# A change to a kernel

A Trainium2 kernel in raw Bass. Each change is traced through the code before it is run; then its result is given, and at the end why.

## The inputs

From the reference program:

~~~python
D_MODEL = 1024
BATCH = 1
SEQ = 512
DEPTH = 2
DEC_BATCH = 1
DEC_SEQ = 32
PAST_LEN = 1024
CHUNK = 64
Q_BLOCK = 128
MLA_HEADS = 8
MLA_D_NOPE = 64
MLA_D_ROPE = 32
MLA_D_V = 64
MLA_Q_RANK = 256
MLA_KV_RANK = 256
MLA_SCALE = (MLA_D_NOPE + MLA_D_ROPE) ** -0.5
ROPE_THETA = 10000.0
MASK_VALUE = -1e30
HG_HEADS = 4
HG_DK = 128
HG_DV = 128
LB_TINY = 1e-30
CM_CHUNK = 128
CM_GROUPS = 4
CM_WIDTH = 512
CM_GROUP_DIM = CM_WIDTH // CM_GROUPS
D_FF = -(-8 * D_MODEL // (3 * 256)) * 256
ALPHA = (2 * DEPTH) ** 0.25
BETA = (8 * DEPTH) ** -0.25
EPS = 1e-5
SPLIT_SIZES = (MLA_Q_RANK, MLA_KV_RANK, MLA_D_ROPE,
               HG_HEADS * HG_DK, HG_HEADS * HG_DK, HG_HEADS * HG_DV, HG_HEADS * HG_DV,
               CM_WIDTH, CM_WIDTH, D_MODEL, D_MODEL, D_MODEL)
D_IN = sum(SPLIT_SIZES)
kernel_name = "hybrid_mla_hgrn2_chunkmlp_stream_step"
~~~

The reference program's inputs, by name, type and shape:

~~~text
x_prompt: float32 [1, 512, 1024]
x_sample: float32 [1, 32, 1024]
cache_mla_ckv: float32 [2, 1, 1024, 256]
cache_mla_krope: float32 [2, 1, 1024, 32]
state_hgrn: float32 [2, 1, 4, 128, 128]
emb_ln_g: float32 [1024]
emb_ln_b: float32 [1024]
w_in: float32 [2, 1024, 6688]
q_norm_g: float32 [2, 256]
w_uq: float32 [2, 256, 768]
w_uk: float32 [2, 256, 8, 64]
kv_norm_g: float32 [2, 256]
w_uv: float32 [2, 256, 8, 64]
hg_lb: float32 [2, 512]
hg_norm_g: float32 [2, 4, 128]
cm_ln_g: float32 [2, 512]
cm_ln_b: float32 [2, 512]
cm_ws: float32 [2, 4, 128, 128]
cm_bs: float32 [2, 4, 128]
w_pa: float32 [2, 512, 1024]
w_pb: float32 [2, 512, 1024]
w_pc: float32 [2, 512, 1024]
w_o: float32 [2, 1024, 1024]
ln1_g: float32 [2, 1024]
ln1_b: float32 [2, 1024]
w_up: float32 [2, 1024, 5632]
w_down: float32 [2, 2816, 1024]
ln2_g: float32 [2, 1024]
ln2_b: float32 [2, 1024]
~~~

## The kernel

This version passes the check below. Parts that the changes do not touch are left out, as marked.

~~~python
from contextlib import ExitStack
import itertools
import numpy as np
import concourse.bass as bass
from concourse import mybir
F32 = mybir.dt.float32
F32R = mybir.dt.float32r
BF16 = mybir.dt.bfloat16
U8 = mybir.dt.uint8
ALU = mybir.AluOpType
ACT = mybir.ActivationFunctionType
AX = mybir.AxisListType
P = 128
DEPTH, D = 2, 1024
NP, NS = 512, 32
T = NP + NS
HALF = T // 2
PAST = 1024
KD = D // P
QR, KVR, ROPE, NOPE, HEADS, DV = 256, 256, 32, 64, 8, 64
QD = NOPE + ROPE
SCALE = QD ** -0.5
MASKED = -1e30
HH, CW, FF = 4, 512, 2816
KF = FF // P
# ... lines 26 to 28 left out
POOL_LO = (1, 3, 5)
LEVELS = [1, 2, 4, 8, 16, 32, 64]
C_CKV, C_KR, C_HQ = QR, QR + KVR, QR + KVR + ROPE
C_HF, C_HI, C_HG, C_CU, C_CV, C_GATE = (C_HQ + 512 * i for i in range(1, 7))
# ... lines 33 to 35 left out
U_UV, U_MB, U_MA, U_WO, U_UP, U_DN, UNITS = 46, 48, 68, 84, 92, 136, 160
# ... lines 37 to 51 left out
def merge_b_order(engine):
# ... lines 53 to 70 left out
    for r in range(4):
        rows_at = {}
# ... lines 73 to 80 left out
            tensor(rows_at[i], "rows", e)
# ... lines 82 to 175 left out
def host_constants():
    i = np.arange(P)
    ident = np.eye(P, dtype=np.float32)
    upper = (i[:, None] <= i[None, :]).astype(np.float32)
    rows = np.zeros((2, 4, T), np.float32)
# ... lines 181 to 198 left out
def program(nc, A, OUT, ctx):
    def sb(name, shape, dt=F32):
        return ctx.enter_context(nc.sbuf_tensor(name, shape, dt))
    xgh, xgl = sb("xh", [P, KD, T + 2], F32R), sb("xl", [P, KD, T + 2], F32R)
# ... lines 203 to 206 left out
    cst = sb("cst", [P, 2 * P + T + 1])
    levelmask = sb("levelmask", [P, len(LEVELS), P], U8)
    ones = sb("ones", [P, 3, P])
    vecs, vcol = sb("vecs", [64, P]), sb("vcol", [P, 64])
    pvec, pcol, lbcol, lbl = sb("pvec", [32, P]), sb("pcol", [P, 32]), sb("lbcol", [P, 4, DEPTH, HH]), sb("lbl", [P, 2, HH])
    tmp, gs = sb("tmp", [P, T]), sb("gs", [P, 2, T])
    small = sb("small", [P, 160])
    ident, upper = cst[:, 0:P], cst[:, P:2 * P]
    rot, late = cst[:, 2 * P:2 * P + T], cst[:, 2 * P + T:2 * P + T + 1]
    ones_d, ones_kv, ones_v = ones[:, 0, :], ones[:, 1, :], ones[:, 2, :]
    V_QG, V_KVG, V_HGG, V_L1G, V_L1B, V_L2G, V_L2B, NV = 0, 2, 4, 8, 16, 24, 32, 40
    V_AG, V_AB = NV, NV + KD
# ... lines 219 to 225 left out
    TOKENS = (0, P, 2 * P, 3 * P, T - P)
# ... lines 227 to 234 left out
    sq = at_off("sq", 115328, [P, 4, T])
    hh, hl = at_off("hh", 17408, [P, KF, T], F32R), at_off("hl", 65280, [P, KF, T], F32R)
    ysum = at_off("ysum", 113152, [P, T])
# ... lines 238 to 248 left out
    S = at_off("S", 101376, [P, 2, HH, P])
# ... lines 250 to 273 left out
    yout = at_off("yout", 17408, [P, 5, D])
    maskin = at_off("maskin", 40000, [P, len(LEVELS), P])
    acc = [ctx.enter_context(nc.psum_tensor(f"acc{i}", [P, 1024], F32)) for i in range(2)]
    ring = ctx.enter_context(nc.psum_tensor("ring", [P, 2048], F32))
    bank = [ring[:, 512 * i:512 * i + 512] for i in range(4)]
    PER = {
# ... lines 280 to 316 left out
    def S_(name):
        if name not in sem:
            sem[name] = ctx.enter_context(nc.semaphore(name))
        return sem[name]
# ... lines 321 to 329 left out
        return S_(name), (16 if name in DMA_SEMS else 1)
    def at(name, layer, k):
        assert k + BEFORE.get(name, 0) > 0 or isinstance(layer, int) and layer > 0, name
        return S_(name), layer * PER[name] + (k + BEFORE.get(name, 0))
    def x_split(layer, k):
        which, k = k // KD, k % KD
# ... lines 336 to 339 left out
    tile_at, group_at = {}, {}
    TILES = 152
    PER["tile_free0"], PER["tile_free1"] = (TILES + 1) // 2, TILES // 2
    GROUPS = PER["group_ready"]
# ... lines 344 to 371 left out
    def tile_freed(name, layer, i=0, per=0):
        t = tile_at[name]
        return at(f"tile_free{t % 2}", layer, t // 2 + 1 + (per // 2) * i)
    def tile_free(name, times=1):
        return inc(f"tile_free{tile_at[name] % 2}", times)
    def group_ready(name, layer):
        return at("group_ready", layer, group_at[name] + 1)
    def group_freed(name, layer):
        g = group_at[name]
        return at(f"group_free{g % 4}", layer, g // 4 + 1)
    def group_free(name):
# ... lines 383 to 394 stand in the diff
        eng.sem_inc(S_(f"{name}_passed"), 1)
    def later_halves(ap, v):
        return ap.rearrange("p (b s m) -> p b s m", s=2, m=LEVELS[v - 1])[:, :, 1, :]
    w_in = A["w_in"].rearrange("l (k p) c -> l p k c", p=P)
    w_gate = A["w_in"][:, :, C_GATE:C_GATE + 3 * D].rearrange("l (k p) (g o c) -> l g o p k c", p=P, g=3, c=P)
    w_pa, w_pb, w_pc, w_o = (A[n].rearrange("l (k p) (o c) -> l o p k c", p=P, c=P) for n in ("w_pa", "w_pb", "w_pc", "w_o"))
    w_up = A["w_up"].rearrange("l (k p) (g f c) -> l g f p k c", p=P, g=2, c=P)
    w_dn = A["w_down"].rearrange("l (k p) (o c) -> l o p k c", p=P, c=P)
    w_uq = A["w_uq"].rearrange("l (k p) (r c) -> l r p k c", p=P, c=2 * QD)
    w_uk = A["w_uk"].rearrange("l (k p) (r h) n -> l r p k (h n)", p=P, h=2)
    w_uv = A["w_uv"].rearrange("l (k p) h v -> l k p (h v)", p=P)
    def raw3(n, k, c, start=0):
        return raw[n % RAW][:, start:start + k * c].rearrange("p (k c) -> p k c", c=c)
# ... lines 408 to 410 left out
    def _(sp):
        def load(l, n, dst, src, i=0, per=0, first=True):
            if first:
                sp.wait_ge(*at("w_lo", l, max(n - RAW + 1, 0) + per * i))
                passed(sp, "sp")
            sp.dma_start(dst, src).then_inc(S_(f"load{n % RAW}"), 16)
        for c in (0, 2):
            sp.dma_start(xin[:, c, :], x_tiles[c]).then_inc(S_(f"xin{c}_load"), 16)
        sp.dma_start(xin[96:128, 4, :], A["x_sample"].rearrange("b t d -> (b t) d")).then_inc(S_("xin4_load"), 16)
        sp.wait_ge(S_("xin3_load"), 16)
        sp.dma_start(raw3(0, 2, 512), w_in[0, :, 0:2, C_CV:C_CV + 512]).then_inc(S_("load0"), 16)
        sp.dma_start(raw3(1, 2, 512), w_in[0, :, 2:4, C_CV:C_CV + 512]).then_inc(S_("load1"), 16)
        for l in layers():
# ... lines 424 to 453 left out
            for n in range(U_MA, U_WO):
                c, part = unit_ma(n)
                if part == 0:
                    load(l, n, raw3(n, KD, P), w_gate[l, 0, c])
                else:
                    load(l, n, raw3(n, 4, P), w_pa[l, c])
            with sp.Fori(0, 2) as i:
                for j in range(4):
                    load(l, U_WO + j, raw3(U_WO + j, KD, P), w_o[l, 4 * i + j], i, 4)
            with sp.Fori(0, KF // 2) as i:
                for j in range(4):
                    load(l, U_UP + j, raw3(U_UP + j, KD, P), w_up[l, j % 2, 2 * i + j // 2], i, 4)
            for c in range(8):
# ... lines 467 to 486 stand in the diff
        ntile = [0]
        def group(name, layer, pro=False):
            g = ngroup[0]
            ngroup[0] += 1
            group_at[name] = g
            if not (pro and g < 4):
                if pro:
                    pe.wait_ge(S_(f"group_free{g % 4}"), g // 4)
                else:
                    pe.wait_ge(*at(f"group_free{g % 4}", layer, g // 4))
            return bank[g % 4]
        def tile(name, layer, i=0, per=0):
            t = ntile[0]
            ntile[0] += 1
            tile_at[name] = t
            pe.wait_ge(*at(f"tile_free{t % 2}", layer, t // 2 + (per // 2) * i))
            return acc[t % 2]
        def unit_ready(layer, n, i=0, per=0):
# ... lines 505 to 512 left out
        def wide(dst, n, ks, hi, lo, k0=0, start=True, stop=True, kw=P, off=0, col=0, ready=None):
# ... lines 514 to 525 left out
        def token_major(layer, first, name):
            dsts = None
            for n in range(4):
# ... lines 529 to 532 left out
                for c in range(5):
                    t0 = c * P if c < 4 else T - P
# ... lines 535 to 562 left out
        ngroup[0] = 0
# ... lines 564 to 587 left out
        def tree_level(layer, v):
# ... lines 589 to 593 left out
            for c in range(5 if v <= 5 else 4):
                g = group(f"tree{v}_{c}", layer)
                w, t0, q0 = (P, c * P, c * P) if c < 4 else (NS, T - P, NP)
# ... lines 597 to 615 left out
        def keys_to_rows(layer, c):
# ... lines 617 to 619 left out
            t0 = c * P if c < 4 else T - P
# ... lines 621 to 650 left out
        def hgrn_sums(layer, c):
            g = group(f"hn{c}", layer)
            pe.wait_ge(*at("h_sq", layer, c + 1))
            t0 = TOKENS[c]
# ... lines 655 to 682 left out
        def latents_to_rows(layer):
            pe.wait_ge(*at("lat_done", layer, 1))
            for c in range(5):
                t0 = c * P if c < 4 else T - P
# ... lines 687 to 693 left out
            for c in range(5):
                t0 = c * P if c < 4 else T - P
# ... lines 696 to 766 left out
        def sample_scores(layer, e):
# ... lines 768 to 772 left out
            for c in range(3):
                g = group(f"ss{e}{c}", layer)
                n = 512 if c < 2 else NS
                ks = slice(512 * c, 512 * c + n)
# ... lines 777 to 810 left out
        def first_norm_squares(layer):
            group("sums0", layer)
            squares = group("squares0", layer)
# ... lines 814 to 816 left out
        def first_norm_sums(layer):
            sums = gbank("sums0")
# ... lines 819 to 822 left out
        def first_norm_last_squares(layer):
            squares = gbank("squares0")
            pe.wait_ge(*at("ln_sq", layer, KD))
# ... lines 826 to 828 left out
        def first_norm_mean(layer, b):
            g = group(f"mean0{b}", layer)
            pe.matmul(g[:, 0:HALF], ones_d, ysum[:, b * HALF:(b + 1) * HALF], start=True, stop=True).then_inc(*inc("group_ready"))
        def first_norm_rstd(layer):
# ... lines 833 to 837 left out
            spread(rest, 0, 79, NS).then_inc(*inc("group_ready"))
        def layer_norm(layer, which):
            sums, squares = group(f"sums{which}", layer), group(f"squares{which}", layer)
            pe.wait_ge(*at("sq_sum", layer, 6 * (which + 1)))
            for c, t0 in enumerate(TOKENS):
                pe.matmul(squares[:, c:c + 1], sq[:, 0, t0:t0 + P], ones_d[:, 0:1], start=c == 0, stop=False, skip_group_check=True)
            pe.wait_ge(*at("res_s", layer, 8 * (which + 1)))
            for c, t0 in enumerate(TOKENS):
                last = pe.matmul(sums[:, c:c + 1], ysum[:, t0:t0 + P], ones_d[:, 0:1], start=c == 0, stop=True, skip_group_check=True)
            last.then_inc(*inc("group_ready"))
            pe.wait_ge(*at("ln_sq", layer, KD * (which + 1)))
            for c, t0 in enumerate(TOKENS):
                last = pe.matmul(squares[:, c:c + 1], sq[:, 3, t0:t0 + P], ones_d[:, 0:1], start=False, stop=True, skip_group_check=True)
            last.then_inc(*inc("group_ready"))
            dst = tile("mean1", layer)
            for b in range(2):
                last = pe.matmul(dst[:, b * 512:b * 512 + HALF], ones_d, ysum[:, b * HALF:(b + 1) * HALF], start=True, stop=True)
            last.then_inc(*inc("ln_stat"))
# ... lines 856 to 861 stand in the diff
            ngroup[0] = ntile[0] = 0
            token_major(l, U_CV, "cv")
            for k in range(4):
                proj(l, U_CU + k, f"cu{k}")
                if k == 0:
                    vector_columns(l)
                if k == 1:
# ... lines 869 to 1016 left out
            t0 = ntile[0]
# ... lines 1018 to 1039 left out
            with pe.Fori(1, KF // 2) as i:
                for j in range(4):
# ... lines 1042 to 1045 left out
                    last.then_inc(*inc("w_used", KF // 2 - 1))
            ntile[0] = t0 + 2 * KF
            for c in range(8):
                for j, (k0, kn) in enumerate(DOWN):
                    n = U_DN + 3 * c + j
                    unit_ready(l, n)
                    if j == 0:
                        dst = tile(f"dn{c}", l)
                    if c == 0:
                        pe.wait_ge(*at("h_lo", l, k0 + kn))
# ... lines 1056 to 1088 stand in the diff
            return act.activation(dst, src, ACT.Copy)
        def loaded(l, n, i=0, per=0):
            act.wait_ge(S_(f"load{n % RAW}"), l * PER[f"load{n % RAW}"] + (LOAD_AT[n] + 4 * per * i))
        def slot_free(l, n, i=0, per=0):
            act.wait_ge(*at("w_used", l, max(n - 1, 0) + per * i))
        def hi_part(l, n, i=0, per=0, times=1, width=SLOT):
            loaded(l, n, i, per)
# ... lines 1096 to 1139 left out
        def gate(l, name, n, k):
# ... lines 1141 to 1143 left out
            act.activation(two(gs[:, k % 2, :]), tile_view(tile_at[f"g{name}{k}"]), ACT.Sigmoid).then_inc(*tile_free(f"g{name}{k}"))
        def early_mean(l, which):
            for b in range(2):
                act.wait_ge(*group_ready(f"early{which}{b}", l))
                copy((gs[:, 0, :] if which else tmp[:, :])[:, b * HALF:(b + 1) * HALF], gbank(f"early{which}{b}")[:, 0:HALF]).then_inc(*group_free(f"early{which}{b}"))
        def square(l, which, k):
            act.wait_ge(*at("ln_centered", l, 7 * which + k + 1))
            if k > 2:
                act.wait_ge(*at("sq_sum", l, 6 * which + k - 2))
            act.activation(sq[:, 1 + (k - 1) % 2 if k else 0, :], y[:, k, :], ACT.Square).then_inc(*inc("ln_sq"))
        def gained_hi(k):
            act.activation(xh[:, k, :], y[:, k, :], ACT.Identity, scale=vcol[:, V_L1G + k:V_L1G + k + 1]).then_inc(*inc("xu_hi"))
        def gain_columns(l):
            copy(xgh[:, :, 0], vcol[:, V_L1G:V_L1G + KD])
            copy(xgh[:, :, 1], vcol[:, V_L1B:V_L1B + KD]).then_inc(*inc("xu_col_hi"))
        def residual_of(l, k):
            act.wait_ge(*at("x_norm", l, k + 1))
            act.activation(y[:, k, :], y[:, k, :], ACT.Identity, bias=vcol[:, V_AB + k:V_AB + k + 1],
                           scale=vcol[:, V_AG + k:V_AG + k + 1]).then_inc(*inc("x_res"))
        def last_square(l, name):
            act.activation(small[:, 80:81], eps, ACT.Sqrt)
            act.wait_ge(*tile_freed(name, l))
            act.activation(sq[:, 3, :], y[:, 7, :], ACT.Square).then_inc(*inc("ln_sq"))
        def norm_std(l, which):
            act.wait_ge(*at("ln_var", l, which + 1))
            act.activation(small[:, 70:75], small[:, 86:91], ACT.Sqrt, bias=eps).then_inc(*inc("ln_std"))
        def first_norm(l):
            last_square(l, "wo7")
            gained_hi(7)
            hi_part(l, U_UP + 1)
            norm_std(l, 0)
            act.wait_ge(*group_ready("rest0", l))
            copy(two(rs[:, :]), wide_group("rstd0")).then_inc(*inc("ln_r"))
# ... lines 1177 to 1182 stand in the diff
            next_hi(l, UNITS + 1)
            act.wait_ge(*at("ln_exact", l, 1))
            copy(two(tmp[:, :]), mean_view(1)).then_inc(*tile_free("mean1"))
            for k in range(KD):
                act.wait_ge(*at("ln_scaled", l, k + 1))
                act.activation(y[:, k, :], y[:, k, :], ACT.Identity, bias=vcol[:, V_L2B + k:V_L2B + k + 1]).then_inc(*inc("ln_biased"))
                act.wait_ge(*at("ln_biased", l, k + 1))
                copy(xh[:, k, :], y[:, k, :]).then_inc(*inc("x_hi"))
        eps = small[:, 95:96]
        def scaled_lo(k):
            act.activation(y[:, k, :], xl[:, k, :].bitcast(F32), ACT.Copy, scale=ALPHA).then_inc(*inc("res_a"))
        def x_to_features(c):
            w, t0, s0 = (P, c * P, 0) if c < 4 else (NS, NP, 96)
            for h in range(2):
                b_ = (2 + 2 * c + h) % 4
                act.wait_ge(S_("pro_group"), 3 + 2 * c + h)
                src = bank[b_][:, :].rearrange("p (k t) -> p k t", k=4)[:, :, s0:s0 + w]
                copy(y[:, 4 * h:4 * h + 4, t0:t0 + w], src).then_inc(S_(f"group_free{b_}"), 1)
        act.dma_start(xin[:, 1, :], x_tiles[1]).then_inc(S_("xin1_load"), 16)
        act.dma_start(pvec[0:8, :], A["emb_ln_g"].rearrange("(k p) -> k p", p=P)).then_inc(S_("xv_load"), 16)
        act.dma_start(pvec[8:16, :], A["emb_ln_b"].rearrange("(k p) -> k p", p=P)).then_inc(S_("xv_load"), 16)
        act.dma_start(pvec[16:24, :], A["hg_lb"].rearrange("l (h p) -> (l h) p", p=P)).then_inc(S_("xv_load"), 16)
        act.dma_start(cst[:, 0:P], A["consts"][:, 0:P]).then_inc(S_("const_load"), 16)
        act.dma_start(xin[:, 3, :], x_tiles[3]).then_inc(S_("xin3_load"), 16)
        act.wait_ge(S_("set_a"), 2)
        for c in range(5):
# ... lines 1209 to 1212 left out
            act.activation(small[:, 40 + c:41 + c], small[:, 11 + 2 * c:12 + 2 * c], ACT.Sqrt, bias=eps).then_inc(S_("emb_std"), 1)
# ... lines 1214 to 1223 left out
        for l in layers():
# ... lines 1225 to 1238 left out
            act.activation(small[:, 40:45], small[:, 10:20].rearrange("p (c s) -> p c s", s=2)[:, :, 1], ACT.Sqrt,
                           bias=eps).then_inc(*inc("cv_std"))
# ... lines 1241 to 1270 left out
            def keys_rows(c):
                act.wait_ge(*group_ready(f"kt{c}", l))
                dst, src = Kt[:, c % 2, :], gbank(f"kt{c}")[:, :]
# ... lines 1274 to 1298 left out
            def hgrn_std(c):
                act.wait_ge(*group_ready(f"hn{c}", l))
                act.activation(small[:, H_STD + HH * c:H_STD + HH * c + HH], gbank(f"hn{c}")[:, 0:HH], ACT.Sqrt,
                               bias=eps).then_inc(*group_free(f"hn{c}"))
# ... lines 1303 to 1356 left out
            def exps(e):
# ... lines 1358 to 1361 left out
                act.activation(prob(e, nk), gbank(f"s{e}")[:, 0:nk], ACT.Exp, bias=small[:, 36 + e % 4:37 + e % 4],
                               scale=SCALE, accum_out=small[:, 32 + e % 4:33 + e % 4]).then_inc(*group_free(f"s{e}"))
# ... lines 1364 to 1367 left out
            for step, *arg in merge_b_order("ACT"):
# ... lines 1369 to 1399 left out
                elif step == "ql_out":
                    pair, = arg
                    act.wait_ge(*group_ready(f"ql{pair}", l))
                    for j in range(2):
                        src = gbank(f"ql{pair}")[:, 0:4 * NS].rearrange("p (k j s) -> p k j s", k=2, j=2)[:, :, j, :]
# ... lines 1405 to 1441 left out
            def sample_heads(e):
                act.wait_ge(*group_ready(f"sa{e}", l))
                src = gbank(f"sa{e}")[0:DV, 0:P].rearrange("p (r j s) -> p r j s", j=2, s=NS)
# ... lines 1445 to 1504 left out
            def up_out(j, f, i, times):
                if j % 2 == 0:
                    act.wait_ge(*at("up_lin", l, 2 * f + 1))
                    act.wait_ge(*at("h_lo", l, f))
                    act.activation(gs[:, 1, :], gs[:, 0, :], ACT.Sigmoid, bias=small[:, UP_COL + 1:UP_COL + 2]).then_inc(*inc("up_sig", times))
                else:
                    act.wait_ge(*at("up_h", l, f + 1))
                    copy(hh[:, f, :], gs[:, 1, :]).then_inc(*inc("h_hi", times))
            for j in range(4):
                hi_part(l, U_UP + j + 2)
                up_out(j, j // 2, 0, 1)
            with act.Fori(1, KF // 2) as i:
                for j in range(4):
                    hi_part(l, U_UP + j + 2, i, 4, KF // 2 - 1)
# ... lines 1519 to 1526 stand in the diff
                    for k in ((0, 1) if c == 0 else (c + 1,) if c < 7 else ()):
# ... lines 1528 to 1537 stand in the diff
            return dve.tensor_tensor(out, a, b, op)
        def f32(ap):
            return ap.bitcast(F32)
        def lo_part(l, n, i=0, per=0, times=1, width=SLOT):
            dve.wait_ge(*at("w_hi", l, n + 1 + per * i))
            tt(wlo[n % 2][:, 0:width], raw[n % RAW][:, 0:width], f32(whi[n % 2][:, 0:width]), ALU.subtract).then_inc(*inc("w_lo", times))
        def negated_lo(out, src, hi):
            dve.scalar_tensor_tensor(out, src, -1.0, hi, ALU.mult, ALU.subtract)
        def next_lo(l, n):
            if n in (U_KR, U_KR + 1):
                dve.wait_ge(*at("w_hi", l, n + 1))
                r = raw3(n, 4, ROPE)
# ... lines 1550 to 1552 left out
                tt(w[:, :, 112:128], r[:, :, 0:16], f32(h[:, :, 112:128]), ALU.subtract).then_inc(*inc("w_lo"))
# ... lines 1554 to 1598 left out
                tt(two(ysum[:, :]), two(ysum[:, :]), tile_view(tile_at[name]), ALU.add).then_inc(*inc("res_s"))
# ... lines 1600 to 1609 left out
        def early_center(l, which, k):
# ... lines 1611 to 1615 left out
            tt(y[:, k, :], y[:, k, :], gs[:, 0, :] if which else tmp[:, :], ALU.subtract).then_inc(*inc("ln_centered" if k < 7 else "ln_ahead"))
# ... lines 1617 to 1619 left out
        def norm_sums(l, which):
            dve.wait_ge(*group_ready(f"sums{which}", l))
            dve.tensor_copy(small[:, 81:86], gbank(f"sums{which}")[:, 0:5]).then_inc(*group_free(f"sums{which}"))
            dve.wait_ge(*group_freed(f"sums{which}", l))
            tt(small[:, 81:86], small[:, 81:86], small[:, 81:86], ALU.mult).then_inc(*inc("ln_square"))
        def norm_var(l, which):
            dve.wait_ge(*group_ready(f"squares{which}", l))
            dve.wait_ge(*at("ln_square", l, which + 1))
            tt(small[:, 86:91], gbank(f"squares{which}")[:, 0:5], small[:, 81:86], ALU.subtract).then_inc(*group_free(f"squares{which}"))
            dve.wait_ge(*group_freed(f"squares{which}", l))
            dve.sem_inc(*inc("ln_var"))
        def norm_rstd(l, which):
            dve.wait_ge(*at("ln_std", l, which + 1))
            dve.reciprocal(small[:, 75:80], small[:, 70:75]).then_inc(*inc("ln_rstd"))
        def first_norm(l):
            norm_sums(l, 0)
            gained_lo(l, 7)
            lo_part(l, U_UP + 1)
            norm_var(l, 0)
            norm_rstd(l, 0)
            dve.wait_ge(*group_ready("mean01", l))
            dve.wait_ge(*at("ln_r", l, 1))
            dve.scalar_tensor_tensor(two(tmp[:, :]), mean_view(0), -1.0, two(rs[:, :]), ALU.mult, ALU.mult).then_inc(*inc("ln_m"))
# ... lines 1643 to 1648 stand in the diff
                    dve.wait_ge(*tile_freed("mean1", l))
                tt(two(y[:, k, :]), two(y[:, k, :]), two(tmp[:, :]) if k else mean_view(1), ALU.subtract).then_inc(*inc("ln_exact"))
            norm_sums(l, 1)
            norm_var(l, 1)
            norm_rstd(l, 1)
            dve.wait_ge(*at("ln_stat", l, 1))
            center(0)
            dve.wait_ge(*at("ln_stat", l, 2))
            rstd = flat_view(tile_at["rstd1"])
            for k in range(KD):
                dve.wait_ge(*at("ln_exact", l, k + 1))
                dve.scalar_tensor_tensor(two(y[:, k, :]), two(y[:, k, :]), vcol[:, V_L2G + k:V_L2G + k + 1], rstd,
                                         ALU.mult, ALU.mult).then_inc(*inc("ln_scaled"))
                if k < KD - 1:
                    center(k + 1)
                if k == 7:
                    dve.wait_ge(*at("ln_scaled", l, KD))
                    dve.sem_inc(*tile_free("rstd1"))
                for j in ((k - 1,) if k < 7 else (6, 7)):
                    if j >= 0 and j not in POOL_LO:
                        dve.wait_ge(*at("x_hi", l, j + 1))
                        tt(xl[:, j, :], y[:, j, :], f32(xh[:, j, :]), ALU.subtract).then_inc(*inc("x_lo_dve"))
                if k == 2:
                    next_lo(l, UNITS + 1)
# ... lines 1673 to 1735 left out
        for l in layers():
# ... lines 1737 to 1759 left out
            def mixed(c):
                dve.wait_ge(*group_ready(f"mix{c}", l))
                w, t0 = (P, c * P) if c < 4 else (NS, NP)
# ... lines 1763 to 1878 left out
            def state_after(c):
# ... lines 1880 to 1884 left out
                if c < 4:
                    dve.wait_ge(*group_freed(f"st{c - 1}", l))
                    src, dst, f0 = S[:, (c - 1) % 2], S[:, c % 2], c * P
                else:
                    dve.wait_ge(*at("s_load", l, 16))
                    src, dst, f0 = S[:, 0], S[:, 0], NP
# ... lines 1891 to 1983 left out
            def rows(e):
# ... lines 1985 to 2054 left out
            for step, *arg in merge_a_order("DVE"):
# ... lines 2056 to 2064 left out
                elif step == "ya_lo":
                    cols = slice(NP, T) if arg[0] else slice(0, NP)
# ... lines 2067 to 2094 left out
            def up_normalised(j, f, i, times):
# ... lines 2096 to 2102 left out
                dve.wait_ge(*tile_freed(f"up{j}", l, i, 4))
                dve.scalar_tensor_tensor(dst, tmp[:, :], small[:, col:col + 1], dst, ALU.mult, ALU.add).then_inc(*inc("up_lin", times))
# ... lines 2105 to 2108 left out
            def up_out(j, f, i, times):
# ... lines 2110 to 2113 left out
                else:
                    dve.wait_ge(*at("h_hi", l, f + 1))
                    tt(hl[:, f, :], gs[:, 1, :], f32(hh[:, f, :]), ALU.subtract).then_inc(*inc("h_lo", times))
# ... lines 2117 to 2120 left out
            with dve.Fori(1, KF // 2) as i:
                for j in range(4):
                    up_normalised(j, 2 * i + j // 2, i, KF // 2 - 1)
                    lo_part(l, U_UP + j + 2, i, 4, KF // 2 - 1)
                    up_out(j, 2 * i + j // 2, i, KF // 2 - 1)
            for c in range(8):
                ahead = (0, 1) if c == 0 else (c + 1,) if c < 7 else ()
                for j in range(3):
                    if j == 0:
                        for k in ahead:
                            times_rstd(k)
# ... lines 2132 to 2148 stand in the diff
        pool.wait_ge(S_("load0"), 16)
        pool.dma_start(cst[:, P:], A["consts"][:, P:]).then_inc(S_("mask_load"), 16)
        pool.dma_start(maskin[:, :, :], A["masks"]).then_inc(S_("mask_load"), 16)
        def f32(ap):
            return ap.bitcast(F32)
        def layer_norm(l, which):
            for k in range(1, 7):
                pool.wait_ge(*at("ln_sq", l, KD * which + k + 1))
                passed(pool, "pool")
                if k > 1:
# ... lines 2159 to 2165 stand in the diff
        for l in layers():
            rows_ = ((V_QG, "q_norm_g", 2), (V_KVG, "kv_norm_g", 2), (V_L1G, "ln1_g", 8), (V_L1B, "ln1_b", 8),
                     (V_L2G, "ln2_g", 8), (V_L2B, "ln2_b", 8))
            for r, name, k in rows_:
                pool.dma_start(vecs[r:r + k, :], A[name].rearrange("l (k p) -> l k p", p=P)[l]).then_inc(S_("vec_load"), 16)
            pool.dma_start(vecs[V_HGG:V_HGG + HH, :], A["hg_norm_g"][l]).then_inc(S_("vec_load"), 16)
            pool.dma_start(wsr[:, :, :], A["cm_ws"].rearrange("l g i j -> l i g j")[l]).then_inc(S_("cm_load"), 16)
            pool.dma_start(cmg[:, :], A["cm_ln_g"].rearrange("(l o) c -> l o c", o=1)[l].broadcast_to([P, CW])).then_inc(S_("cm_load"), 16)
            pool.dma_start(cmb[:, :], A["cm_ln_b"].rearrange("(l o) c -> l o c", o=1)[l].broadcast_to([P, CW])).then_inc(S_("cm_load"), 16)
            pool.dma_start(cbs[:, :], A["cm_bs"].rearrange("(l o) g i -> l o (g i)", o=1)[l].broadcast_to([P, CW])).then_inc(S_("cm_load"), 16)
            pool.wait_ge(*at("cv_done", l, 5))
            passed(pool, "pool")
            pool.dma_start(OUT["v_s"][l, 0], vcm[96:128, 4, :]).then_inc(S_("v_out"), 16)
            pool.wait_ge(*group_freed("st3", l))
            passed(pool, "pool")
            pool.dma_start(OUT["st_p"][l, 0].rearrange("h k v -> k h v"), S[:, 1, :, :]).then_inc(S_("s_out"), 16)
            pool.wait_ge(*group_ready("st3", l))
            passed(pool, "pool")
            pool.dma_start(S[:, 0, :, :], A["state_hgrn"].rearrange("l b h k v -> l (b k) h v")[l]).then_inc(S_("s_load"), 16)
            pool.wait_ge(*group_freed("st4", l))
            passed(pool, "pool")
            pool.dma_start(OUT["st_s"][l, 0].rearrange("h k v -> k h v"), S[:, 0, :, :]).then_inc(S_("s_out"), 16)
# ... lines 2188 to 2190 left out
            for j in range(2):
                pool.dma_start(qp[96:100, j, :], A["mask_rows"][0]).then_inc(S_("mask_rows"), 16)
                pool.dma_start(kp[96:100, j, :], A["mask_rows"][1]).then_inc(S_("mask_rows"), 16)
            pool.wait_ge(*at("s_out", l, 32))
            pool.wait_ge(*at("yb_lo", l, HH))
            passed(pool, "pool")
            pool.dma_start(ctm[:, 0:8, :], A["cache_mla_ckv"].rearrange("l b (c p) r -> l p (b c) r", p=P)[l]).then_inc(S_("c_load"), 16)
            pool.dma_start(krc[:, :, :], A["cache_mla_krope"].rearrange("l b (c p) r -> l p (b c) r", p=P)[l]).then_inc(S_("c_load"), 16)
            pool.wait_ge(*group_freed("krtm", l))
            passed(pool, "pool")
            pool.dma_start(OUT["ckv_p"][l, 0].rearrange("(c p) r -> p c r", p=P), ktm[:, :, :]).then_inc(S_("ktm_out"), 16)
            pool.dma_start(OUT["ckv_s"][l, 0], ctm[96:128, 8, :]).then_inc(S_("ktm_out"), 16)
# ... lines 2203 to 2208 stand in the diff
        pool.wait_ge(*at("s_out", DEPTH, 0))
    wrong = {n: (k, PER.get(n)) for n, k in used.items() if PER.get(n) != k * (16 if n in DMA_SEMS else 1)}
    assert not wrong, wrong
_INS = ["x_prompt", "x_sample", "cache_mla_ckv", "cache_mla_krope", "state_hgrn", "emb_ln_g", "emb_ln_b",
        "w_in", "q_norm_g", "w_uq", "w_uk", "kv_norm_g", "w_uv", "hg_lb", "hg_norm_g", "cm_ln_g", "cm_ln_b",
        "cm_ws", "cm_bs", "w_pa", "w_pb", "w_pc", "w_o", "ln1_g", "ln1_b", "w_up", "w_down", "ln2_g", "ln2_b"]
_OUTS = {"y_p": (1, NP, D), "y_s": (1, NS, D), "ckv_p": (DEPTH, 1, NP, KVR), "kr_p": (DEPTH, 1, NP, ROPE),
         "st_p": (DEPTH, 1, HH, P, P), "ckv_s": (DEPTH, 1, NS, KVR), "kr_s": (DEPTH, 1, NS, ROPE),
         "st_s": (DEPTH, 1, HH, P, P), "v_s": (DEPTH, 1, NS, CW)}
# ... lines 2218 to 2234 left out
~~~

## The check

Each version is built for the chip and then run in the instruction-level simulator with its race detector on. The run must end, and the outputs must be finite and agree with the reference within bounds. A version can fail by a data race, a semaphore race, a deadlock, NaN or inf, wrong values, a read of memory that it has not written, or a refusal by the build. The simulator fills memory that was never written with NaN and refuses most reads of bytes that still belong to an earlier tile. The race detector takes semaphore waits and drains, with what follows from them, as order. Queue order serves between TensorE's matmuls and transposes, except in the row-tile case below; on another engine it does not order a compute instruction's write after an earlier compute instruction's read, whatever the distance. It also counts as data races, when nothing orders them, two engines on one PSUM bank and 32-partition quadrant, reads included; two matmuls from different row tiles of one tiling mode into one bank and quadrant; and two Pool instructions in which different Q7 cores both read or both write the same 16 partitions, the cores being counted from each operand's start partition. A wait on an engine's compute instruction covers its earlier compute instructions. Most reads of SBUF or PSUM bytes last written under another tensor's name are refused, padding included.

## Change 1, to the kernel above

~~~diff
--- before.py
+++ after.py
@@ -383,12 +383,30 @@
         return inc(f"group_free{group_at[name] % 4}")
     def gbank(name):
         return bank[group_at[name] % 4]
-    def rows_at(c, h):
-        if c == 4:
-            return acc[tile_at["yT4"] % 2][:, 512 * h:512 * h + 512]
-        if h == 0:
-            return bank[c][:, :]
-        return acc[tile_at["yT01"] % 2][:, 512 * c:512 * c + 512] if c < 2 else bank[c - 2][:, :]
+    LAST = DEPTH - 1
+    ROWS = ((0, 0), (1, 0), (2, 0), (3, 0), (0, 1), (1, 1), (2, 1), (3, 1), (4, 0), (4, 1))
+    SPREAD = 66
+    gain_rows = (cst[0:SPREAD, 2 * P:2 * P + 512], gs[0:SPREAD, 1, 0:512])
+    gain_split = xgh[:, 0:2, :].rearrange("p k t -> p (k t)")[:, 0:D]
+    token_stats = xgl[:, 2, 0:5 * SPREAD].rearrange("p (c w) -> p c w", w=SPREAD)
+    stat_rows = xgl[:, 3, 0:T]
+    last_gained = tmp[:, :]
+    END = {
+        "scalar": ["gain_hi", *(f"gain{k}" for k in range(7)), "std", "std_hi", "std_hi2", "stat_rows"],
+        "vector": ["gain_lo", "gain7", "mean", "mean_sq", "mean_hi", "mean_hi2", "mean_lo", "var", "rstd", "std_lo", "sample_stats"],
+        "tensor": ["sums", "squares", "stats_turned", "rows0", "rows1", "sample_stats_turned", *(f"rows{i}" for i in range(2, 10))],
+    }
+    def end_inc(engine, name):
+        return S_(f"end_{engine}"), 1
+    def end_at(engine, name):
+        return S_(f"end_{engine}"), END[engine].index(name) + 1
+    def rows_slot(i):
+        if i in (3, 4, 5, 6):
+            t = tile_at["yA" if i < 5 else "yB"] % 2
+            return acc[t][:, 512 * ((i + 1) % 2):512 * ((i + 1) % 2) + 512]
+        return gbank(f"yT{i % 7}")
+    def rows_of(ap, c):
+        return ap[P - NS:P] if c == 4 else ap
     def used_unit(layer, n):
         return at("w_used", layer, n + 1)
     def passed(eng, name):
@@ -467,20 +485,18 @@
                 for j, (k0, kn) in enumerate(DOWN):
                     n = U_DN + 3 * c + j
                     load(l, n, raw3(n, kn, P), w_dn[l, c, :, k0:k0 + kn, :])
-            for n in range(2):
-                load(l, UNITS + n, raw3(n, 2, 512), w_in[1 - l, :, 2 * n:2 * n + 2, C_CV:C_CV + 512])
-        for h, chunks in enumerate(((0, 1, 2, 3, 4), (4, 0, 1, 2, 3))):
-            for i, c in enumerate(chunks):
-                if i % 2:
-                    sp.wait_ge(S_("y_dve"), 2 * h + i // 2 + 1)
-                else:
-                    sp.wait_ge(S_("y_act"), 3 * h + i // 2 + 1)
-                cols = slice(512 * h, 512 * h + 512)
-                if c < 4:
-                    sp.dma_start(OUT["y_p"][0, c * P:(c + 1) * P, cols], yout[:, c, cols]).then_inc(S_("y_out"), 16)
-                else:
-                    sp.dma_start(OUT["y_s"][0][:, cols], yout[96:128, 4, cols]).then_inc(S_("y_out"), 16)
-        sp.wait_ge(S_("y_out"), 160)
+            for n in range(2 if l < LAST else 0):
+                load(l, UNITS + n, raw3(n, 2, 512), w_in[l + 1, :, 2 * n:2 * n + 2, C_CV:C_CV + 512])
+        y_rows = OUT["y_p"][0].rearrange("(c p) d -> p c d", p=P)
+        for i, (c, h) in enumerate(((0, 0), (2, 0), (0, 1), (2, 1))):
+            sp.wait_ge(S_("y_act"), i + 1)
+            sp.wait_ge(S_("y_dve"), i + 1)
+            cols = slice(512 * h, 512 * h + 512)
+            sp.dma_start(y_rows[:, c:c + 2, cols], yout[:, c:c + 2, cols]).then_inc(S_("y_out"), 16)
+        sp.wait_ge(S_("y_act"), 5)
+        sp.wait_ge(S_("y_dve"), 5)
+        sp.dma_start(OUT["y_s"][0], yout[96:128, 4, :]).then_inc(S_("y_out"), 16)
+        sp.wait_ge(S_("y_out"), 80)
     @block.tensor
     def _(pe):
         ngroup = [0]
@@ -856,6 +872,68 @@
             dst = tile("rstd1", layer)
             pe.wait_ge(*at("ln_rstd", layer, 2))
             row_rstd(dst, 75).then_inc(*inc("ln_stat"))
+        def to_rows(i, ks):
+            c, h = ROWS[i]
+            g, t0 = rows_slot(i), c * P
+            for k in ks:
+                pe.wait_ge(*end_at("scalar" if k < 7 else "vector", f"gain{k}"))
+                src = last_gained if k == 7 else y[:, k, :]
+                pe.matmul(rows_of(g[:, (k % 4) * P:(k % 4 + 1) * P], c), src[:, t0:min(t0 + P, T)], ident,
+                          start=k % 4 == 0, stop=False, skip_group_check=True)
+        def mean_and_bias(i):
+            c, h = ROWS[i]
+            pe.matmul(rows_slot(i), stat_rows[0:SPREAD, TOKENS[c]:TOKENS[c] + P],
+                      gain_split[0:SPREAD, 512 * h:512 * h + 512], start=False, stop=True,
+                      skip_group_check=True).then_inc(*end_inc("tensor", f"rows{i}"))
+        def rows_ahead(layer, j):
+            if j == 0:
+                for i in range(2):
+                    group(f"yT{i}", layer)
+                    to_rows(i, range(4))
+            else:
+                group("yT2", layer)
+                to_rows(2, range(4))
+                tile("yA", layer)
+                to_rows(3, range(4))
+                to_rows(4, (4, 5))
+        def last_norm(layer):
+            stats = group("yStats", layer)
+            pe.wait_ge(*at("sq_sum", layer, 12))
+            for c, t0 in enumerate(TOKENS):
+                pe.matmul(stats[:, c:c + 1], sq[:, 0, t0:t0 + P], ones_d[:, 0:1], start=c == 0, stop=False, skip_group_check=True)
+            pe.wait_ge(*at("res_s", layer, 16))
+            for c, t0 in enumerate(TOKENS):
+                last = pe.matmul(stats[:, 8 + c:9 + c], ysum[:, t0:t0 + P], ones_d[:, 0:1], start=False, stop=True, skip_group_check=True)
+            last.then_inc(*end_inc("tensor", "sums"))
+            tile("yB", layer)
+            to_rows(5, (4, 5, 6))
+            pe.wait_ge(*at("ln_sq", layer, 2 * KD))
+            pe.wait_ge(*end_at("vector", "mean"))
+            for c, t0 in enumerate(TOKENS):
+                last = pe.matmul(stats[:, c:c + 1], sq[:, 3, t0:t0 + P], ones_d[:, 0:1], start=False, stop=True, skip_group_check=True)
+            last.then_inc(*end_inc("tensor", "squares"))
+            to_rows(6, (4, 5, 6))
+            to_rows(4, (6,))
+            pe.wait_ge(*end_at("scalar", "std_hi2"))
+            pe.wait_ge(*end_at("vector", "std_lo"))
+            for c in range(4):
+                last = pe.transpose(stats[0:SPREAD, c * P:(c + 1) * P], token_stats[:, c, :].bitcast(F32), ident)
+            last.then_inc(*end_inc("tensor", "stats_turned"))
+            for i in (4, 5, 6):
+                to_rows(i, (7,))
+            pe.wait_ge(*end_at("scalar", "stat_rows"))
+            pe.wait_ge(*end_at("vector", "gain_lo"))
+            for i in range(7):
+                mean_and_bias(i)
+                if i == 1:
+                    pe.transpose(stats[0:SPREAD, 0:NS], token_stats[P - NS:P, 4, :].bitcast(F32),
+                                 ident[P - NS:P, P - NS:P]).then_inc(*end_inc("tensor", "sample_stats_turned"))
+            for i, freed in ((7, ("y_act", 1)), (8, ("y_dve", 1)), (9, ("y_act", 2))):
+                pe.wait_ge(S_(freed[0]), freed[1])
+                to_rows(i, range(4 * ROWS[i][1], 4 * ROWS[i][1] + 4))
+                if i == 8:
+                    pe.wait_ge(*end_at("vector", "sample_stats"))
+                mean_and_bias(i)
         for name in PRIMED["tensor"]:
             pe.sem_inc(S_(name), 1)
         for l in layers():
@@ -1056,33 +1134,14 @@
                     wide(dst, n, kn, hh, hl, k0=k0, start=j == 0, stop=j == 2).then_inc(*inc("w_used"))
                     if c == 1 and j == 0:
                         early_mean(l, 1, "dn0")
-            layer_norm(l, 1)
-            assert ngroup[0] == GROUPS, ngroup
-            assert ntile[0] == TILES, (ntile, TILES)
-        ngroup[0] = ntile[0] = 0
-        rows = [group(f"yT{c}", DEPTH) for c in range(4)]
-        rows.append(tile("yT4", DEPTH)[:, 0:512])
-        for k in range(4):
-            pe.wait_ge(*at("ln_biased", DEPTH - 1, k + 1))
-            for c, t0 in enumerate(TOKENS):
-                last = pe.transpose(rows[c][:, k * P:(k + 1) * P], y[:, k, t0:t0 + P], ident)
-                if k == 3:
-                    last.then_inc(S_("y_group"), 1)
-        for c in (4, 0, 1, 2, 3):
-            if c == 4:
-                g = acc[tile_at["yT4"] % 2][:, 512:1024]
-            elif c < 2:
-                if c == 0:
-                    tile("yT01", DEPTH)
-                g = acc[tile_at["yT01"] % 2][:, 512 * c:512 * c + 512]
+                    if l == LAST and c == 7 and j < 2:
+                        rows_ahead(l, j)
+            if l == LAST:
+                last_norm(l)
             else:
-                pe.wait_ge(S_("y_act" if c == 2 else "y_dve"), 1)
-                g = bank[c - 2]
-            for k in range(4, KD):
-                if c == 4:
-                    pe.wait_ge(*at("ln_biased", DEPTH - 1, k + 1))
-                last = pe.transpose(g[:, (k - 4) * P:(k - 3) * P], y[:, k, TOKENS[c]:TOKENS[c] + P], ident)
-            last.then_inc(S_("y_group"), 1)
+                layer_norm(l, 1)
+                assert ngroup[0] == GROUPS, ngroup
+                assert ntile[0] == TILES, (ntile, TILES)
     @block.scalar
     def _(act):
         def copy(dst, src):
@@ -1177,6 +1236,25 @@
             act.wait_ge(*at("ln_r", l, 1))
             act.sem_inc(*group_free("rstd0"))
             act.sem_inc(*group_free("rest0"))
+        def gained(l, k):
+            act.wait_ge(*at("res_s", l, 8 + (1, 1, 2, 3, 4, 5, 7)[k]))
+            act.wait_ge(*at("ln_sq", l, KD + k + 1))
+            act.activation(y[:, k, :], y[:, k, :], ACT.Identity, scale=vcol[:, V_L2G + k:V_L2G + k + 1]).then_inc(*end_inc("scalar", f"gain{k}"))
+        def rows_out(i):
+            c, h = ROWS[i]
+            act.wait_ge(*end_at("tensor", f"rows{i}"))
+            act.activation(rows_of(yout[:, c, 512 * h:512 * h + 512], c), rows_of(rows_slot(i), c), ACT.Identity,
+                           scale=rows_of(small[:, 75 + c:76 + c], c)).then_inc(S_("y_act"), 1)
+        def last_norm(l):
+            last_square(l, "dn7")
+            act.wait_ge(*end_at("vector", "var"))
+            for dst, name in ((small[:, 70:75], "std"), (token_stats[:, :, 1], "std_hi"), (token_stats[:, :, 65], "std_hi2")):
+                act.activation(dst, small[:, 86:91], ACT.Sqrt, bias=eps).then_inc(*end_inc("scalar", name))
+            act.wait_ge(*end_at("tensor", "stats_turned"))
+            copy(stat_rows[0:SPREAD, 0:NP], gbank("yStats")[0:SPREAD, :]).then_inc(*end_inc("scalar", "stat_rows"))
+            act.wait_ge(*end_at("vector", "rstd"))
+            for i in range(0, 10, 2):
+                rows_out(i)
         def second_norm(l):
             last_square(l, "dn7")
             norm_std(l, 1)
@@ -1519,8 +1597,12 @@
                     up_out(j, 2 * i + j // 2, i, KF // 2 - 1)
             for n in range(U_DN, UNITS):
                 c, j = divmod(n - U_DN, 3)
-                if n > U_DN:
+                if U_DN < n < UNITS - 1 or n == UNITS - 1 and l < LAST:
                     next_hi(l, n + 1)
+                if l == LAST and (c, j) == (1, 1):
+                    act.wait_ge(S_("gain_load"), 192)
+                    copy(gain_split[0:SPREAD, 0:512], gain_rows[0])
+                    copy(gain_split[0:SPREAD, 512:1024], gain_rows[1]).then_inc(*end_inc("scalar", "gain_hi"))
                 if j == 0 and c == 1:
                     early_mean(l, 1)
                 if j == 2:
@@ -1528,10 +1610,12 @@
                         residual_of(l, k)
                     for k in ((0, 1) if c == 2 else (c - 1,) if c > 2 else ()):
                         square(l, 1, k)
-            second_norm(l)
-        for i, c in ((0, 0), (2, 2), (4, 4), (5, 4), (7, 1), (9, 3)):
-            act.wait_ge(S_("y_group"), i + 1)
-            copy(yout[:, c, 512 * (i // 5):512 * (i // 5) + 512], rows_at(c, i // 5)).then_inc(S_("y_act"), 1)
+                        if l == LAST:
+                            gained(l, k)
+            if l == LAST:
+                last_norm(l)
+            else:
+                second_norm(l)
     @block.vector
     def _(dve):
         def tt(out, a, b, op):
@@ -1643,6 +1727,37 @@
             dve.wait_ge(*at("ln_m", l, 1))
             for name in ("mean00", "mean01"):
                 dve.sem_inc(*group_free(name))
+        def rows_out(i):
+            c, h = ROWS[i]
+            dve.wait_ge(*end_at("tensor", f"rows{i}"))
+            dve.tensor_scalar(rows_of(yout[:, c, 512 * h:512 * h + 512], c), rows_of(rows_slot(i), c),
+                              rows_of(small[:, 75 + c:76 + c], c), None, ALU.mult).then_inc(S_("y_dve"), 1)
+        def last_norm(l):
+            mean, mean_sq, stats = small[:, 81:86], small[:, 20:25], gbank("yStats")
+            dve.wait_ge(*tile_freed("dn7", l))
+            dve.tensor_scalar(last_gained, y[:, 7, :], vcol[:, V_L2G + 7:V_L2G + 8], None, ALU.mult).then_inc(*end_inc("vector", "gain7"))
+            dve.wait_ge(*end_at("tensor", "sums"))
+            dve.tensor_copy(mean, stats[:, 8:13]).then_inc(*end_inc("vector", "mean"))
+            dve.wait_ge(*end_at("vector", "mean"))
+            tt(mean_sq, mean, mean, ALU.mult).then_inc(*end_inc("vector", "mean_sq"))
+            dve.tensor_scalar(token_stats[:, :, 0], mean, -1.0, None, ALU.mult).then_inc(*end_inc("vector", "mean_hi"))
+            dve.tensor_scalar(token_stats[:, :, 64], mean, -1.0, None, ALU.mult).then_inc(*end_inc("vector", "mean_hi2"))
+            dve.wait_ge(*end_at("vector", "mean_hi"))
+            dve.scalar_tensor_tensor(token_stats[:, :, 32], mean, -1.0, f32(token_stats[:, :, 0]),
+                                     ALU.mult, ALU.subtract).then_inc(*end_inc("vector", "mean_lo"))
+            dve.wait_ge(*end_at("tensor", "squares"))
+            dve.wait_ge(*end_at("vector", "mean_sq"))
+            tt(small[:, 86:91], stats[:, 0:5], mean_sq, ALU.subtract).then_inc(*end_inc("vector", "var"))
+            dve.wait_ge(*end_at("scalar", "std"))
+            dve.reciprocal(small[:, 75:80], small[:, 70:75]).then_inc(*end_inc("vector", "rstd"))
+            dve.wait_ge(*end_at("scalar", "std_hi"))
+            tt(token_stats[:, :, 33], small[:, 70:75], f32(token_stats[:, :, 1]), ALU.subtract).then_inc(*end_inc("vector", "std_lo"))
+            dve.wait_ge(*end_at("vector", "rstd"))
+            rows_out(1)
+            dve.wait_ge(*end_at("tensor", "sample_stats_turned"))
+            dve.tensor_copy(stat_rows[0:SPREAD, NP:T], stats[0:SPREAD, 0:NS]).then_inc(*end_inc("vector", "sample_stats"))
+            for i in range(3, 10, 2):
+                rows_out(i)
         def second_norm(l):
             def center(k):
                 if k == 1:
@@ -2132,17 +2247,21 @@
                     if j == 1:
                         for k in ahead:
                             less_mean(l, k)
-                    if (c, j) != (0, 0):
+                    if (c, j) not in ((0, 0), (7, 2)) or (c, j) == (7, 2) and l < LAST:
                         next_lo(l, U_DN + 3 * c + j + 1)
+                    if l == LAST and (c, j) == (1, 1):
+                        dve.wait_ge(*end_at("scalar", "gain_hi"))
+                        tt(gain_split[64:66, 0:512], gain_rows[0][64:66], f32(gain_split[64:66, 0:512]), ALU.subtract)
+                        tt(gain_split[64:66, 512:1024], gain_rows[1][64:66], f32(gain_split[64:66, 512:1024]), ALU.subtract).then_inc(*end_inc("vector", "gain_lo"))
                     if (c, j) == (1, 2):
                         early_center(l, 1, 0)
                     if (c, j) == (6, 2):
                         early_center(l, 1, 7)
                 residual(l, 1, c, f"dn{c}", used_unit(l, U_DN + 3 * c + 2))
-            second_norm(l)
-        for i, c in ((1, 1), (3, 3), (6, 0), (8, 2)):
-            dve.wait_ge(S_("y_group"), i + 1)
-            dve.tensor_copy(yout[:, c, 512 * (i // 5):512 * (i // 5) + 512], rows_at(c, i // 5)).then_inc(S_("y_dve"), 1)
+            if l == LAST:
+                last_norm(l)
+            else:
+                second_norm(l)
     @block.gpsimd
     def _(pool):
         pool.memset(xin[0:96, 4, :], 0.0).then_inc(S_("xin_zero"), 1)
@@ -2159,7 +2278,7 @@
                     pool.wait_ge(*at("sq_sum", l, 6 * which + k - 1))
                     passed(pool, "pool")
                 pool.tensor_tensor(sq[:, 0, :], sq[:, 1 + (k - 1) % 2, :], sq[:, 0, :], ALU.add).then_inc(*inc("sq_sum"))
-            for k in POOL_LO if which else ():
+            for k in POOL_LO if which and l < LAST else ():
                 pool.wait_ge(*at("x_hi", l, k + 1))
                 passed(pool, "pool")
                 pool.tensor_tensor(xl[:, k, :], y[:, k, :], f32(xh[:, k, :]), ALU.subtract).then_inc(*inc("x_lo_pool"))
@@ -2203,6 +2322,18 @@
             pool.dma_start(OUT["kr_p"][l, 0].rearrange("(c p) r -> p c r", p=P), krtm[:, 0:4, :]).then_inc(S_("ktm_out"), 16)
             pool.dma_start(OUT["kr_s"][l, 0], krtm[96:128, 4, :]).then_inc(S_("ktm_out"), 16)
             layer_norm(l, 0)
+            if l == LAST:
+                pool.wait_ge(*at("h_lo", l, KF))
+                pool.wait_ge(*used_unit(l, U_DN))
+                for rows in gain_rows:
+                    pool.memset(rows, 0.0).then_inc(S_("gain_zero"), 1)
+                pool.memset(f32(token_stats), 0.0).then_inc(S_("gain_zero"), 1)
+                pool.wait_ge(S_("gain_zero"), 3)
+                passed(pool, "pool")
+                for h, rows in enumerate(gain_rows):
+                    for r in (0, 32, 64):
+                        for i, name in enumerate(("ln2_g", "ln2_b")):
+                            pool.dma_start(rows[r + i:r + i + 1], A[name][l:l + 1, 512 * h:512 * h + 512]).then_inc(S_("gain_load"), 16)
             layer_norm(l, 1)
         pool.wait_ge(*at("v_out", DEPTH, 0))
         pool.wait_ge(*at("ktm_out", DEPTH, 0))
~~~

### Trace

1. Hunks in order.
- Helpers: `rows_at` gives way to `ROWS`, `SPREAD` = 66, views `gain_rows` (cst, gs[:,1]), `gain_split` (xgh k 0:2), `token_stats` (xgl k 2), `stat_rows` (xgl k 3), `last_gained` = tmp, semaphores `end_*`, and `rows_slot` (banks yT0..2, acc tiles yA, yB).
- SP: no prefetch in the last layer; five output DMAs, `y_out` 80.
- PE: `to_rows`, `mean_and_bias`, `rows_ahead`, `last_norm`; a new group yStats.
- PE: the old tail is removed and `rows_ahead` runs at c = 7, j = 0, 1.
- ACT: `gained`, `rows_out`, `last_norm`; `gain_hi` copies; the last `next_hi` is dropped.
- DVE: `rows_out`, `last_norm`; `gain_lo`; the last `next_lo` is dropped.
- Pool: no `x_lo_pool` in the last layer; three memsets and 12 DMAs on `gain_load`.

2. Builder assert `wrong`. Do the dropped increments break `PER.get(n) != k * ...`? `inc` and `used` are left out. The new semaphores use `S_` directly. Whether `used` counts one layer or all of them is not printed. The new `2 if l < LAST` needs an integer `l`, and `layers()` is also left out.

3. DMA counts. There are 2 × 3 × 2 = 12 DMAs × 16 = 192, and `act.wait_ge(S_("gain_load"), 192)` waits for the full total. `gain_zero` has 3 increments and a wait for 3. `y_out` is 5 × 16 = 80. All agree.

4. END order against issue order.
- ACT: gain_hi at (1,1); gain0 and gain1 at c = 2; gain2..gain6 at c = 3..7; then std, std_hi, std_hi2, stat_rows.
- DVE: gain_lo, gain7, mean, mean_sq, mean_hi, mean_hi2, mean_lo, var, rstd, std_lo, sample_stats.
- PE: sums, squares, stats_turned, rows0, rows1, sample_stats_turned, rows2..9.
Each list matches its engine.

5. Deadlock at `rows_ahead`? At c = 7, j = 1, `to_rows(4, (4, 5))` waits for gain5, which ACT issues at (6,2). It needs `res_s` 8+5 and `ln_sq` KD+6, both from earlier chunks. gain6 comes at (7,2) and is first needed in `last_norm`. `tile("yA")` takes the acc slot of dn6, which DVE frees in `residual(l,1,6)`. yB takes the slot of dn7, freed in `residual(l,1,7)` after unit 159. The banks yT0, yT1, yT2 and yStats are four consecutive groups, so four distinct banks. No cycle appears.

6. `gained` writes y[:,k] in place. `ln_sq` KD+k+1 orders it after ACT's own `square` read. The `res_s` index orders it after DVE reads up to that residual; the body of `residual` is left out. For k = 7, ACT's `last_square` and DVE's gain7 both only read y[:,7], and the result goes to tmp, whose last layer-1 readers (`up_normalised`, `less_mean`) precede the waited `tile_freed("dn7")` on DVE.

7. Pool memsets. Is cst[0:66, 256:768] free? It is `rot`, up to column 800, and `late` is column 800, outside the range. The rope readers lie long before `h_lo` KF. gs[:,1] is last read by `tt(hl[:, f, :], gs[:, 1, :], ...)`, which increments `h_lo`; that waits on `h_hi`, so ACT's read is covered too. `early_mean(l,1)` uses gs[:,0] only. xgl and xgh are read by the up matmuls, and `used_unit(l, U_DN)` is a later PE instruction, which covers them. The first two memsets both start at partition 0, so each core writes the same partitions in both; the third likewise. The Q7 rule is met.

8. `gain_split` columns 0:1024 lie inside 2 × 546 = 1092. ACT writes them after `gain_load`, which follows the Pool waits. DVE rewrites rows 64:66 after `gain_hi`; both inputs start at partition 64, one quadrant. PE reads after `gain_lo`. Are DVE and ACT writes to `token_stats` ordered after the Pool memset? ACT waited on `gain_load`, which follows `gain_zero` 3; DVE waited on `gain_hi`. Yes.

9. Arithmetic. Rows 0/1 hold hi × hi, 32/33 lo(stat) × hi(gain), 64/65 hi(stat) × lo(gain). The sum is g·y − mean·g + std·b, then × rstd, which is the layer norm. Other rows are 0 × 0.

10. yStats bank, written-bits. `start=c == 0` clears the bank's bits once. The sums in columns 8:13 find clear bits and overwrite; the last squares accumulate on columns 0:5. The Trainium skill page "PSUM — Partial Sum Buffer" states this idiom for disjoint columns.

11. yStats bank, engines. DVE's read of 8:13 is followed by `pe.wait_ge(... "mean")`. DVE's `var` read precedes the transposes via `std_lo`. ACT's `stat_rows` copy precedes the sample transpose via the `stat_rows` wait. DVE's `sample_stats` copy waits on `sample_stats_turned`. The sample transpose uses row tile 96, the earlier ones full rows; the ACT wait chain orders them. Its neighbours `mean_and_bias` write other banks.

12. Do `mean_hi2` and `mean_lo` finish before PE reads? `std_lo` is later on DVE and covers them. ACT's `std` write of small[:,70:75] follows `var`, later than DVE's first-norm read. `rstd` rewrites small[:,75:80], whose PE reader belongs to the first norm and precedes `squares`.

13. `to_rows` bits. `start=k % 4 == 0` clears the bank at k = 0 or 4, and later k overwrite clear columns; `mean_and_bias` then adds over all 512. Slots: i = 3 → yA 0:512, i = 4 → yA 512:1024, 5 and 6 → yB, 7, 8, 9 → yT0, yT1, yT2. Reuse waits: `y_act` 1 (row 0), `y_dve` 1 (row 1), `y_act` 2 (row 2). ACT reads even i and DVE odd i, always different banks.

14. Sample rows, i = 8 and 9. `to_rows` writes only partitions 96:128 with `start`, so only quadrant 3 is cleared. `mean_and_bias` writes all 128 partitions: on 0:96 it adds to finite data of rows 1 and 2, with bits set, and those partitions are never read. It reads `stat_rows[:, 416:544]`: 416:512 from ACT, 512:544 from DVE, after the `sample_stats` wait at i = 8. The column-tiled 32-wide matmul and the 66-row matmul share a bank, but both start at row 0, so queue order serves.

15. A write of stat_rows[:,512:544] by DVE against PE reads of 0:512 in i = 2..7: the columns are disjoint. Sample transposition reads token_stats[96:128, 4], written for all partitions, since TOKENS[4] = 416 places the sample at 96:128.

16. yout at offset 17408 overlays hh; 5 × 4096 = 20480 bytes. The writes follow `rows{i}`, after all down matmuls. SP's pairs: (0,0) rows 0, 1; (2,0) rows 2, 3; (0,1) rows 4, 5; (2,1) rows 6, 7; sample rows 8, 9. Each matches `y_act` and `y_dve` i+1.

17. Legality. A memset through an fp32 view of an F32R tensor later read via an F32 bitcast, and a `[0:66]` float32r matmul are new. On a check of float32r producers, or a 32-row transpose at partition 96 into 66 partitions, the Trainium skill does not say; it lists tile starts 0/32/64/96 as allowed.

18. Weighing. No fault follows from the printed lines. The open risks are a build refusal (steps 2, 17) and unprinted readers in step 6. The riskiest new access is the reuse of yStats by three engines, closed by waits, among them those on `mean`, `std_lo`, `stat_rows` and `sample_stats_turned`. The forecast is a pass.

Verdict before the run: it passes the check (chance of passing: 62 in 100).

### Result

The version passed the check. It also gave the right result on a Trainium2 chip.

## Why change 1 passed

A near version failed with a data race:

~~~text
PsumBankConflict: PSUM bank conflict (core 0): PE WRITE(ring) and the earlier DVE READ(ring) both use PSUM bank 5, partitions 0-31, and nothing orders them: the earlier instruction is DVE instruction #1859 and engine PE is only synchronized with DVE instructions through #1857.
Prior Instruction I-19637 : DVE TensorCopy wait:S[end_tensor]>=1 out=[dt.float32@small_set+81:[[160, 128], [1, 5]]] in=[dt.float32@ring_set+520:[[2048, 128], [1, 5]]]  update:S[end_vector]++1
[cut]
~~~

From that version to this one:

~~~diff
--- before.py
+++ after.py
@@ -394,5 +394,5 @@
     END = {
         "scalar": ["gain_hi", *(f"gain{k}" for k in range(7)), "std", "std_hi", "std_hi2", "stat_rows"],
-        "vector": ["gain_lo", "gain7", "mean", "mean_sq", "mean_hi", "mean_hi2", "mean_lo", "var", "rstd", "std_lo", "stat_rows", "sample_stats"],
+        "vector": ["gain_lo", "gain7", "mean", "mean_sq", "mean_hi", "mean_hi2", "mean_lo", "var", "rstd", "std_lo", "sample_stats"],
         "tensor": ["sums", "squares", "stats_turned", "rows0", "rows1", "sample_stats_turned", *(f"rows{i}" for i in range(2, 10))],
     }
@@ -909,4 +909,5 @@
             to_rows(5, (4, 5, 6))
             pe.wait_ge(*at("ln_sq", layer, 2 * KD))
+            pe.wait_ge(*end_at("vector", "mean"))
             for c, t0 in enumerate(TOKENS):
                 last = pe.matmul(stats[:, c:c + 1], sq[:, 3, t0:t0 + P], ones_d[:, 0:1], start=False, stop=True, skip_group_check=True)
@@ -922,5 +923,5 @@
                 to_rows(i, (7,))
             pe.wait_ge(*end_at("scalar", "stat_rows"))
-            pe.wait_ge(*end_at("vector", "stat_rows"))
+            pe.wait_ge(*end_at("vector", "gain_lo"))
             for i in range(7):
                 mean_and_bias(i)
@@ -1251,5 +1252,5 @@
                 act.activation(dst, small[:, 86:91], ACT.Sqrt, bias=eps).then_inc(*end_inc("scalar", name))
             act.wait_ge(*end_at("tensor", "stats_turned"))
-            copy(stat_rows[0:SPREAD, 2 * P:4 * P], gbank("yStats")[0:SPREAD, 2 * P:4 * P]).then_inc(*end_inc("scalar", "stat_rows"))
+            copy(stat_rows[0:SPREAD, 0:NP], gbank("yStats")[0:SPREAD, :]).then_inc(*end_inc("scalar", "stat_rows"))
             act.wait_ge(*end_at("vector", "rstd"))
             for i in range(0, 10, 2):
@@ -1752,6 +1753,4 @@
             dve.wait_ge(*end_at("scalar", "std_hi"))
             tt(token_stats[:, :, 33], small[:, 70:75], f32(token_stats[:, :, 1]), ALU.subtract).then_inc(*end_inc("vector", "std_lo"))
-            dve.wait_ge(*end_at("tensor", "stats_turned"))
-            dve.tensor_copy(stat_rows[0:SPREAD, 0:2 * P], stats[0:SPREAD, 0:2 * P]).then_inc(*end_inc("vector", "stat_rows"))
             dve.wait_ge(*end_at("vector", "rstd"))
             rows_out(1)
~~~

The change is most exposed in the `yStats` bank, which PE, DVE and ACT use in turn in `last_norm`. PE writes the sums to `stats[:, 8 + c:9 + c]`, DVE copies them with `dve.tensor_copy(mean, stats[:, 8:13])`, and PE then accumulates the last squares into `stats[:, c:c + 1]` of the same bank. The columns are disjoint, but the check counts two engines on one bank and quadrant as a race. The Trainium skill page "PSUM — Partial Sum Buffer" agrees: different addresses in one bank and quadrant still collide, with an error and wrong data.

The line that removes the reported race is `pe.wait_ge(*end_at("vector", "mean"))`, placed before the last squares loop. The near version lacks it. The prior instruction in its message is that copy: output `small_set+81`, five columns, input `ring_set+520`, which is 512 + 8, waiting on `end_tensor>=1`, the "sums" increment. The message names a PE write to `ring` but the text is cut before the instruction; by the printed code it is a matmul on `sq[:, 3, t0:t0 + P]`, since `to_rows(5, (4, 5, 6))` writes `acc` and the later writes to this bank wait on `std_lo`. Without the wait, PE goes from `ln_sq` straight to that matmul while DVE may still read the bank.

The later uses of the bank are ordered by the waits on `squares`, `std_lo`, `stats_turned`, `stat_rows` and `sample_stats_turned`. The repair also gives ACT the copy of columns 0:256 that DVE made in the near version. There both engines read the bank after `stats_turned` with nothing between them, which the check also counts as a race, though the printed message does not report it.

The trace in hindsight. Step 11 decided it: it named the wait on "mean" after DVE's read of 8:13, which the near version lacks. Step 13 is false in "always different banks": yT0 is read by ACT for i = 0 and by DVE for i = 7, and yT1 and yT2 are likewise read by both engines. What orders those reads is the reuse waits that the step lists, since PE rewrites each bank between them. Steps 2, 5 and 6 rested on left-out lines (`inc`, `used`, `layers()`, `residual`). The pass settles the build doubts of steps 2 and 17 and the unprinted readers of step 6.

To carry over. When a change packs several results into disjoint columns of one PSUM bank, check that each PE write that follows a DVE or ACT read of that bank and quadrant is ordered after that read, by a wait on its increment or on that of a later compute instruction of the same engine, or by what follows from other waits and drains, whatever the columns.
